# A change to a kernel

A Trainium2 kernel in raw Bass. Each change is traced through the code before it is run; then its result is given, and at the end why.

## The inputs

From the reference program:

~~~python
D_MODEL = 1024
BATCH = 1
SEQ = 128
DEPTH = 2
DEC_BATCH = 1
DEC_SEQ = 256
PAST_LEN = 128
GRID_W = 64
N_MIXERS = 2
N_HYENA_LAYERS = (DEPTH + 1) // 2
N_ATTN_LAYERS = DEPTH // 2
SHORT_CONV = 3
FILTER_HIDDEN = 64
N_BANDS = 16
POS_EMB_DIM = 1 + 2 * N_BANDS
DECAY_TARGET = 1e-2
FAST_DECAY_PCT = 0.3
SLOW_DECAY_PCT = 1.5
N_HEADS = 16
HEAD_DIM = D_MODEL // N_HEADS
WIN_ROWS = 8
WIN_COLS = 16
Q_BLOCK = 128
N_GROUPS = 4
EXPERTS_PER_GROUP = 4
N_EXPERTS = N_GROUPS * EXPERTS_PER_GROUP
TOP_K = 2
D_EXPERT = 512
DEEPNORM_ALPHA = (2 * DEPTH) ** 0.25
DEEPNORM_BETA = (8 * DEPTH) ** -0.25
LN_EPS = 1e-5
kernel_name = 'hybrid_hyena_natten_hmoe_diffusion_step'
~~~

The reference program's inputs, by name, type and shape:

~~~text
x_prompt: float32 [1, 128, 1024]
x_sample: float32 [1, 256, 1024]
cache_k: float32 [1, 1, 16, 128, 64]
cache_v: float32 [1, 1, 16, 128, 64]
c: float32 [1, 1024]
c_ctx: float32 [1024]
w_ada: float32 [2, 1024, 6144]
b_ada: float32 [2, 6144]
ln_g: float32 [2, 2, 1024]
ln_b: float32 [2, 2, 1024]
hy_w_in: float32 [1, 1024, 3072]
hy_b_in: float32 [1, 3072]
hy_conv_w: float32 [1, 3, 3072]
hy_conv_b: float32 [1, 3072]
hy_f_w1: float32 [1, 33, 64]
hy_f_b1: float32 [1, 64]
hy_f_w2: float32 [1, 64, 64]
hy_f_b2: float32 [1, 64]
hy_f_w3: float32 [1, 64, 2048]
hy_f_freq: float32 [1, 64]
hy_decay: float32 [1, 2048]
hy_d: float32 [1, 1024]
hy_w_out: float32 [1, 1024, 1024]
hy_b_out: float32 [1, 1024]
na_w_qkv: float32 [1, 1024, 3072]
na_b_qkv: float32 [1, 3072]
na_rpb: float32 [1, 16, 15, 31]
na_w_out: float32 [1, 1024, 1024]
na_b_out: float32 [1, 1024]
moe_w_group: float32 [2, 1024, 4]
moe_b_group: float32 [2, 4]
moe_w_expert: float32 [2, 1024, 16]
moe_b_expert: float32 [2, 16]
moe_w_up: float32 [2, 16, 1024, 1024]
moe_w_down: float32 [2, 16, 512, 1024]
~~~

## The kernel

This version passes the check below. Parts that the changes do not touch are left out, as marked.

~~~python
import math
from contextlib import ExitStack
import numpy as np
import concourse.bass as bass
from concourse import mybir
D = 1024
KT = D // 128
PROMPT, SAMPLE = 128, 256
TOK = PROMPT + SAMPLE
TT = TOK // 128
COND = [0, 1, 1]
DEPTH = 2
# ... lines 13 to 15 left out
PAIRS = HEADS // 2
EXPERTS, GROUPS, PER_GROUP = 16, 4, 4
FE = 512
SLOT_TOK = 32
MAX_NB = TOK // SLOT_TOK
MAX_BLOCKS = 2 * TOK // SLOT_TOK + EXPERTS
FH, FEAT = 64, 33
ALPHA = (2 * DEPTH) ** 0.25
# ... lines 24 to 26 left out
TILE_AT = [1, PROMPT + 2, PROMPT + 2 + 128]
NEG = -1.0e30
RING = 6
# ... lines 30 to 45 stand in the diff
            slots = [turn[s % len(turn)] for s in range(MOE_W)]
            turn, at = [s for s in slots[-len(turn):] if s < RING], 0
        else:
            slots = [turn[(at + s) % RING] for s in range(n)]
            at += n
        for slot in slots:
            loads[slot] = loads.get(slot, 0) + 1
            W_SLOT.append(slot)
            W_COUNT.append(loads[slot])
            W_PREV.append(last.get(slot))
            last[slot] = len(W_SLOT) - 1
place_weights()
def ending(l):
    return [(f"out{l}_00", 1), (f"out{l}_01", 1), (f"out{l}_10", 1), (f"xf{l}_0", 2), (f"out{l}_11", 1), (f"logit{l}_0", 1), (f"tok{l}_0", 2),
            (f"out{l}_20", 1), (f"xf{l}_1", 2), (f"out{l}_21", 1), (f"logit{l}_1", 1), (f"tok{l}_1", 2),
            (f"gf{l}", 1), (f"xf{l}_2", 2), (f"logit{l}_2", 1), (f"tok{l}_2", 2), (f"rank{l}", 1)]
G_AT = {}
_at = 0
# ... lines 64 to 73 stand in the diff
    shift = 0
    for first, fixed, bank in (("out0_00", "xf0_2", 4), ("xm1_0", "xm1_0", 0), ("out1_00", "xf1_2", 4)):
        if g >= G_AT[first]:
            shift = bank - G_AT[fixed] % 8
    return (g + shift) % 8
def ada_row(n):
    return 0 if n == 0 else 2 * n - 1
def ada_col(n, count):
# ... lines 82 to 85 left out
V_COLS = 312
MLP_W1, MLP_W2, MLP_COL = TOK, TOK + FH, TOK + 3 * FH
MLP_COLS = MLP_COL + 3
# ... lines 89 to 93 left out
def shape_constants():
# ... lines 95 to 101 left out
    cp, sp = tables(PROMPT)
# ... lines 103 to 124 left out
def side_by_side(A, feat, cols):
    vectors = np.concatenate([A[n].reshape(-1, 128) for n in ("b_ada", "c_ctx", "c")]
                             + [A["na_b_qkv"][0, 0:2 * D].reshape(-1, 128)]
                             + [A[n].reshape(-1, 128) for n in ("hy_b_in", "hy_conv_w", "hy_conv_b", "ln_g", "ln_b")])
    first = np.concatenate([vectors.T, np.eye(128, dtype=np.float32), cols], axis=1)
    mlp = np.zeros((128, MLP_COLS), np.float32)
    mlp[:FEAT, 0:TOK] = feat
    mlp[:FEAT, MLP_W1:MLP_W1 + FH] = A["hy_f_w1"][0]
    for half in range(2):
# ... lines 134 to 140 stand in the diff
    band = (col[None] >= start[:, None]) & (col[None] < start[:, None] + WIN_COLS)
    row = np.arange(ROWS)
    dr = row[None] - row[:, None] + WIN_ROWS - 1
    dc = np.clip(col[None] - col[:, None], 1 - WIN_COLS, WIN_COLS - 1) + WIN_COLS - 1
    table = np.concatenate([rpb.reshape(HEADS, -1), np.full((HEADS, 1), NEG, np.float32)], axis=1)
    where = dr[:, None, :, None] * (2 * WIN_COLS - 1) + dc[None, :, None, :]
    where = np.where(band[None, :, None, :], where, table.shape[1] - 1).reshape(2, 128, SAMPLE)
    laid = table[:, where].reshape(PAIRS, 2, 2, 128, SAMPLE).transpose(2, 0, 3, 1, 4)
    return np.ascontiguousarray(laid.reshape(2 * PAIRS, 128, 2, SAMPLE))
def build(nc, A, y_prompt, y_sample, new_k, new_v):
# ... lines 151 to 153 left out
    AX = mybir.AxisListType.X
    ctx = ExitStack()
    with ctx:
        origin = (nc.sbuf_base + 31) // 32 * 32
        def at(name, shape, offset, dt=f32):
            return nc.alloc_sbuf_tensor_at(name, shape, dt, offset=origin + offset)
        RA = RING * 16384
        RX0 = RA + 12288 + 12384
        RTOK = RX0 + 12384
        RK = RTOK + 12288
        RM = RK + 24576
        RS = RM + 15872
        ring = [at(f"ring{r}", [128, 4096], r * 16384) for r in range(RING)]
# ... lines 167 to 173 left out
        mlp = at("mlp", [128, MLP_COLS], RA)
# ... lines 175 to 195 left out
        rows = at("rows", [128, 3, D], RK)
# ... lines 197 to 202 left out
        P = at("P", [128, 3, 2, 384], RM + 4096)
# ... lines 204 to 245 left out
        gate = at("gate", [128, 2, D], o)
# ... lines 247 to 249 left out
        first = at("first", [128, V_COLS + 136], o); o += 4 * V_COLS + 544
        VT, ident, cols = first[:, 0:V_COLS], first[:, V_COLS:V_COLS + 128], first[:, V_COLS + 128:V_COLS + 136]
        mod = [at(f"mod{l}", [128, 48, 2], o + 384 * l) for l in range(2)]; o += 768
# ... lines 253 to 258 left out
        credit = at("credit", [128, 8], o); o += 32
        fold = at("fold", [128, 8, 2], o - 32 - 192)
        assert origin + o <= nc.sbuf_usable_end, (origin + o, nc.sbuf_usable_end)
        ps = [ctx.enter_context(nc.psum_tensor(f"bank{i}", [128, 512], f32)) for i in range(8)]
        def sem(name):
            return ctx.enter_context(nc.semaphore(name))
        w_loaded = [sem(f"w_loaded{r}") for r in range(RING + EXTRA)]
        expert_done = [sem(f"expert_done{l}") for l in range(DEPTH)]
        group_ready = sem("group_ready")
        evacuated = [sem(f"evacuated{b}") for b in range(8)]
        first_in, x_in, filt_in, rows_in, rows_moe_in, moe_in, att_in, dft_in = (
# ... lines 270 to 275 stand in the diff
        tmp_ready, Y_moved = sem("tmp_ready"), sem("Y_moved")
        ftmp_ready, hsum_ready = sem("ftmp_ready"), sem("hsum_ready")
        dabs_ready, guards_ready, z_ready, z_used, u_ready, Y_ready = (
            sem(n) for n in ("dabs_ready", "guards_ready", "z_ready", "z_used", "u_ready", "Y_ready"))
        var_ready, sd_ready, mean_ready, norm_done, ln_done, dve_step = (
            sem(n) for n in ("var_ready", "sd_ready", "mean_ready", "norm_done", "ln_done", "dve_step"))
        ex_ready, ex_done, M_ready, nb_ready, idx_ready = (
            sem(n) for n in ("ex_ready", "ex_done", "M_ready", "nb_ready", "idx_ready"))
        s_ready, max_ready, p_ready, rden_ready, t_ready, pv_done, o_evac, bias_in, pad_ready = (
            sem(n) for n in ("s_ready", "max_ready", "p_ready", "rden_ready", "t_ready", "pv_done", "o_evac",
                             "bias_in", "pad_ready"))
        pt_ready = [sem(f"pt_ready{i}") for i in range(2)]
        scaled = [sem(f"scaled{i}") for i in range(2)]
        bias_in = [sem(f"bias_in{i}") for i in range(3)]
        kv_out = sem("kv_out")
        spread_ready, spread_evac, wk_ready, acc_ready, eye_ready, affine_half, pool_ln, eps_ready = (
            sem(n) for n in ("spread_ready", "spread_evac", "wk_ready", "acc_ready", "eye_ready", "affine_half", "pool_ln", "eps_ready"))
        y_out = sem("y_out")
        slots_cleared = [sem(f"slots_cleared{l}") for l in range(DEPTH)]
        slots = [nc.dram_tensor(f"slots{l}", [(MAX_BLOCKS + 4) * SLOT_TOK, D], f32).ap() for l in range(DEPTH)]
        moe_sems = []
        for l in range(DEPTH):
            moe_sems.append({n: sem(f"{n}{l}") for n in (
# ... lines 299 to 303 left out
        def acc_spans(t):
            if t < 2:
                return [(acc_at(t, o), slice(256 * o, 256 * o + 256)) for o in range(4)]
# ... lines 307 to 312 stand in the diff
            eng.wait_ge(group_ready, g + 1)
        def wait_evacuated(eng, g):
            eng.wait_ge(evacuated[g % 8], g // 8 + 1)
        def wait_all_evacuated(eng, end):
            for g in range(end - 8, end):
                wait_evacuated(eng, g)
        @block.sync
        def _(sp):
            def last_group(j):
                for seg, _, _, count in COND_SEG:
                    if 0 <= j - W_AT[seg] < count:
                        return G_AT[seg] + ada_row(j - W_AT[seg])
                for l in range(DEPTH):
                    if 0 <= j - W_AT[f"out{l}"] < OUT_W:
                        return G_AT[f"out{l}_2{j - W_AT[f'out{l}']}"]
# ... lines 328 to 335 stand in the diff
                    return
                for l in range(DEPTH):
                    m = W_AT[f"moe{l}"]
# ... lines 339 to 344 stand in the diff
                sp.dma_start(w_view(i, k, 4096 // k), src.rearrange("(k p) n -> p k n", p=128)
                             ).then_inc(w_loaded[W_SLOT[i]], 16)
            def load_biases():
                sp.wait_ge(ln_done, TT * 2)
                for m in range(2 * PAIRS):
                    if m >= 3:
                        sp.wait_ge(max_ready, 2 * (PAIRS + m - 2))
                    sp.dma_start(bm[:, m % 3, :, 0:SAMPLE], A["na_bias"][m]).then_inc(bias_in[m % 3], 16)
            def experts(l):
                up, down = A["moe_w_up"][l], A["moe_w_down"][l]
                first = W_AT[f"moe{l}"]
                def piece(i, src):
                    sp.dma_start(w_view(i, 4, 1024), src.rearrange("o (k p) n -> p (o k) n", p=128)
                                 ).then_inc(w_loaded[W_SLOT[i]], 16)
                S = moe_sems[l]
                for i in range(MOE_W):
# ... lines 361 to 363 left out
                    if i < RING:
                        wait_slot_free(first + i)
                    elif i == RING:
                        sp.wait_ge(group_ready, G_AT[f"tok{l}_2"] + 2)
                        sp.wait_ge(ln_done, TT * (2 * l + 1))
                    elif i == RING + 3:
                        sp.wait_ge(S["slots_filled"], 96)
                        sp.wait_ge(S["gathered"], 3)
                    elif i == RING + 4:
                        sp.wait_ge(S["x_added"], 1)
                    elif i >= RING + EXTRA:
                        sp.wait_ge(expert_done[l], (i - RING - EXTRA) // 3 + 1)
                    piece(first + i, up[e:e + 1, c * 512:(c + 1) * 512, :] if c < 2 else down[e:e + 1, :, :])
            def rows_after_experts(l):
                sp.wait_ge(expert_done[l], EXPERTS - 1)
                for src, r in ((A["ln_g"][l, 1], 1), (A["ln_b"][l, 1], 2)):
                    sp.dma_start(rows_moe[:, r, :], bass.AP(src.tensor, src.offset, [[0, 128], [1, D]])).then_inc(rows_moe_in, 16)
            def cond(k):
# ... lines 382 to 387 stand in the diff
            for d in range(2):
                sp.dma_start(fw3[d * FH:(d + 1) * FH, :], A["hy_f_w3"][0][:, d * D:(d + 1) * D]).then_inc(filt_in, 16)
            cond(0)
            cond(1)
# ... lines 392 to 412 stand in the diff
            rows_after_experts(1)
            for t in (1, 2, 0):
                if t == 0:
                    sp.wait_ge(pool_ln, 1)
                else:
                    sp.wait_ge(ln_done, 3 * TT + t)
                dst = y_prompt[0] if t == 0 else y_sample[0, (t - 1) * 128:t * 128, :]
                sp.dma_start(dst, x[:, t, :]).then_inc(y_out, 16)
            sp.wait_ge(y_out, 48)
        @block.gpsimd
        def _(pool):
# ... lines 424 to 434 left out
            def clear_slots(l):
                pool.dma_start(slots[l].rearrange("(a p) d -> p a d", p=SLOT_TOK),
                               A["k_zero"].unsqueeze(1).to_broadcast([SLOT_TOK, MAX_BLOCKS + 4, D])).then_inc(slots_cleared[l], 16)
            pool.wait_ge(group_ready, G_AT["in_1"] + 4)
# ... lines 439 to 446 left out
            def load_rows(l, bias):
                row_to_all(rows[:, 0, :], bias, D).then_inc(rows_in, 16)
# ... lines 449 to 505 left out
        def _(pe):
# ... lines 507 to 512 left out
            def cond(name, l, n0, count):
                for n in range(count + 1):
                    if n < count:
                        i = W_AT[name] + n
                        out = bank(G_AT[name] + ada_row(n))
                        wait_weights(pe, i)
                        w = w_view(i, 8, 512)
                        for k in range(KT):
                            q = slice(32 * (k % 4), 32 * (k % 4) + 32)
                            last = mm(out[q, :], scond[:, k, :], w[:, k, :], k < 4, k >= 4)
                        last.then_inc(group_ready, 1)
                    if n >= 1:
                        out = bank(G_AT[name] + ada_col(n - 1, count))
                        wait_evacuated(pe, G_AT[name] + ada_row(n - 1))
                        for f in range(4):
                            last = mm(out[:, 2 * f:2 * f + 2],
                                      arow_at[l][:, (n0 + n - 1) % 2, f * 128:(f + 1) * 128], cond_sum[:])
                        last.then_inc(group_ready, 1)
            def gates(name, l, first_col, conds=(0, 1)):
                for c in conds:
                    for h in range(2):
                        g = G_AT[name] + 2 * (c - conds[0]) + h
                        out = bank(g)
                        for j in range(4):
                            col = mod[l][:, first_col + 4 * h + j, c:c + 1]
                            last = mm(out[:, j * 128:(j + 1) * 128], col.to_broadcast([128, 128]), ident[:])
                        last.then_inc(group_ready, 1)
# ... lines 540 to 593 left out
            wait_all_evacuated(pe, G_AT["xm0"] + KT)
            for s in range(IN_W):
# ... lines 596 to 598 left out
                for f in range(4):
                    out = bank(G_AT[f"in_{s}"] + f)
                    for k in range(KT):
                        last = mm(out[:, 0:TOK], w[:, k, f * 128:(f + 1) * 128], hT0[:, k, :], k == 0, k == KT - 1)
                    last.then_inc(group_ready, 1)
                if s == 0:
                    pe.wait_ge(dft_in, 32)
                    for q in range(3):
# ... lines 607 to 613 stand in the diff
            for n in range(6):
# ... lines 615 to 621 stand in the diff
                out = bank(G_AT["inv"] + j)
                js = slice(j * 128, (j + 1) * 128)
                mm(out[:, 0:128], Y[:, 0, 0, js], Cpi, True, False)
# ... lines 625 to 631 left out
            pe.wait_ge(mod_ready, 2)
            gates("gm0", 0, 16)
            wait_all_evacuated(pe, G_AT["out0_00"])
            def project_out(l, src):
# ... lines 636 to 643 left out
                def turn(t):
# ... lines 645 to 650 left out
                def logits(t):
                    out = bank(G_AT[f"logit{l}_{t}"])
                    for h in range(2):
                        wait_evacuated(pe, G_AT[f"xf{l}_{t}"] + h)
# ... lines 655 to 683 left out
            def moe(l):
# ... lines 685 to 713 left out
                first = W_AT[f"moe{l}"]
# ... lines 715 to 794 left out
            project_out(0, yT)
            moe(0)
            pe.wait_ge(norm_done, 2 * TT + 2)
# ... lines 798 to 812 stand in the diff
                    out = bank(G_AT["qk"] + 4 * s + f)
                    for k in range(KT):
# ... lines 815 to 821 stand in the diff
                    out = bank(G_AT["v"] + TT * h + t)
                    for k in range(KT):
                        last = mm(out[:, :], hT[:, k, t * 128:(t + 1) * 128], w[:, k, :], k == 0, k == KT - 1)
                    last.then_inc(group_ready, 1)
            for h in range(2):
                out = bank(G_AT["kctx"] + h)
# ... lines 828 to 833 stand in the diff
            def scores(u):
                t, j = divmod(u, PAIRS)
                if u >= 2:
# ... lines 837 to 885 left out
        def _(act):
            act.wait_ge(first_in, 16)
            act.wait_ge(scond_zero, 1)
            nc.scalar.activation(scond[:, :, 0:2].rearrange("p k c -> p c k"),
                                 VT[:, V_CC:V_CC + 16].rearrange("p (c k) -> p c k", c=2), ACT.Silu).then_inc(scond_ready, 1)
            def cond(name, l, n0, count):
                for n in range(count + 1):
                    if n < count:
                        g = G_AT[name] + ada_row(n)
                        wait_group(act, g)
                        nc.scalar.activation(arow_at[l][:, (n0 + n) % 2, :], ps[bank_of(g)][:, :], ACT.Copy
                                             ).then_inc(evacuated[g % 8], 1)
                    if n >= 1:
                        g = G_AT[name] + ada_col(n - 1, count)
                        f = 4 * (n0 + n - 1)
                        wait_group(act, g)
                        nc.scalar.activation(mod[l][:, f:f + 4, :].rearrange("p f c -> p (f c)"), ps[bank_of(g)][:, 0:8],
                                             ACT.Copy).then_inc(evacuated[g % 8], 1)
# ... lines 904 to 910 left out
            nc.scalar.activation(mh2[:], marg[:], ACT.Sin).then_inc(mh_ready, 1)
            decays(1)
            cond(*COND_SEG[0])
# ... lines 914 to 919 stand in the diff
                    wait_group(act, g)
                    nc.scalar.activation(K[:, q, 1, h * 512:(h + 1) * 512], ps[bank_of(g)][:, :], ACT.Copy).then_inc(evacuated[g % 8], 1)
            def modulate_odd(name, l, shift, scale, dst=hT):
                for j in range(1, KT, 2):
                    g = G_AT[name] + j
                    wait_group(act, g)
                    for c, (a, b) in enumerate(((0, PROMPT), (PROMPT, TOK))):
                        last = nc.scalar.activation(dst[:, j, a:b], ps[bank_of(g)][:, a:b], ACT.Identity,
                                                    bias=mod[l][:, shift + j, c:c + 1], scale=mod[l][:, scale + j, c:c + 1])
                    last.then_inc(evacuated[g % 8], 1)
            act.wait_ge(mod_ready, 1)
# ... lines 931 to 934 left out
            for n in range(24):
# ... lines 936 to 939 left out
                for a, b, at_ in SEQ_AT:
                    last = nc.scalar.activation(zt[:, n % 2, at_:at_ + b - a], ps[bank_of(g)][:, a:b], ACT.Identity,
                                                bias=VT[:, V_BIN + n:V_BIN + n + 1])
                last.then_inc(evacuated[g % 8], 1)
                if n == 3:
# ... lines 945 to 952 stand in the diff
                g = G_AT["ut"] + n
# ... lines 954 to 960 stand in the diff
                nc.scalar.activation(sd[:, 0, t:t + 1], mv[:, t, 1:2], ACT.Sqrt, bias=credit[:, 7:8]).then_inc(sd_ready, 1)
                act.wait_ge(mean_ready, TT * n + t + 1)
                if n % 2 == 1 and t == 0:
                    act.wait_ge(var_ready, TT * n + 2)
                spans = [(x[:, t, hs], hs) for hs in (slice(0, 512), slice(512, 1024))] if n % 2 == 0 else acc_spans(t)
                for i, (src, cs) in enumerate(spans):
                    ins = nc.scalar.activation(x[:, t, cs], src, ACT.Identity, bias=sd[:, 2, t:t + 1], scale=sd[:, 0, t:t + 1])
                    if len(spans) == 2 or i % 2 == 1:
                        ins.then_inc(norm_done, 1)
            def modulate_upper(name, l, shift, scale, t):
# ... lines 971 to 976 left out
                last.then_inc(evacuated[g % 8], 1)
            def rows_of(l, t):
                for h in range(2):
                    g = G_AT[f"tok{l}_{t}"] + h
                    wait_group(act, g)
                    nc.scalar.activation(tok[:, t, :].rearrange("a (j m p) -> a m j p", j=4, m=KT)[:, 4 * h:4 * h + 4, :, :],
                                         ps[bank_of(g)][:, :].rearrange("a (m j p) -> a m j p", m=4, j=4), ACT.Copy
                                         ).then_inc(evacuated[g % 8], 1)
            def moe(l):
# ... lines 986 to 995 left out
                nc.scalar.activation(gate_s[:].rearrange("p c n -> p (c n)"), ps[bank_of(g)][:, :], ACT.Copy).then_inc(evacuated[g % 8], 1)
# ... lines 997 to 1009 left out
                def load_rows(n, b):
                    act.wait_ge(S["xgT_ready"], n - 1)
                    for j in range(4):
                        act.dma_start(group_row[b][32 * j:32 * j + 32, :],
                                      slots[l][bass.ds(n * SLOT_TOK, SLOT_TOK), 256 * j:256 * j + 256]).then_inc(S[f"rows{b}_in"], 16)
                def gated(g):
                    act.wait_ge(S["up_ready"], g + 1)
                    nc.scalar.activation(sa[:], ps[0][:, 0:128], ACT.Silu).then_inc(S["sa_ready"], 1)
# ... lines 1018 to 1043 left out
                if l == 0:
                    modulate_upper("xm1_0", 1, 0, 8, 0)
                normalize(2 * l + 1, 2)
                if l == 0:
                    modulate_upper("xm1_1", 1, 0, 8, 1)
                    modulate_upper("xm1_2", 1, 0, 8, 2)
# ... lines 1050 to 1055 stand in the diff
                nc.scalar.activation(kT[:, j, :], ps[bank_of(g)][:, 0:TOK], ACT.Identity,
                                     bias=VT[:, V_BQK + KT + j:V_BQK + KT + j + 1]).then_inc(evacuated[g % 8], 1)
            for g in (G_AT["v"], G_AT["v"] + TT):
# ... lines 1059 to 1061 left out
            for h in range(2):
                g = G_AT["kctx"] + h
                wait_group(act, g)
                nc.scalar.activation(kst[:, h * 512:(h + 1) * 512], ps[bank_of(g)][:, :], ACT.Copy).then_inc(evacuated[g % 8], 1)
            for h in range(2):
                wait_evacuated(act, G_AT["kctx"] + h)
# ... lines 1068 to 1070 left out
            def exponentials(u):
                for i in range(2):
                    m = slice(2 * u + i, 2 * u + i + 1)
                    act.wait_ge(max_ready, 2 * u + i + 1)
                    if u < PAIRS:
                        if u >= 3 and i == 0:
                            act.wait_ge(t_ready, u - 2)
                        ins = nc.scalar.activation(P[:, u % 3, i, 0:128], ps[2 * (u % 2) + i][:, 0:128], ACT.Exp,
                                                   bias=nmax[:, m], accum_out=den[:, m])
                    else:
                        ins = nc.scalar.activation(P[:, u % 3, i, :], P[:, u % 3, i, :], ACT.Exp, bias=nmax[:, m],
                                                   scale=-1.0, accum_out=den[:, m])
                    ins.then_inc(p_ready, 1)
# ... lines 1084 to 1088 left out
                nc.scalar.activation(PT[:, u % 2, 0, 0:n], ps[4][:, 0:n], ACT.Copy).then_inc(pt_ready[0], 1)
            for n in range(units + 2):
                if n < units:
# ... lines 1092 to 1097 stand in the diff
        def _(dve):
            v = nc.vector
            steps = [0]
            def link(ins):
                steps[0] += 1
                ins.then_inc(dve_step, 1)
                dve.wait_ge(dve_step, steps[0])
            v.memset(scond[:], 0.0).then_inc(scond_zero, 1)
            v.memset(credit[:, 7:8], LN_EPS).then_inc(eps_ready, 1)
            dve.wait_ge(first_in, 16)
# ... lines 1108 to 1115 stand in the diff
                for a in (8, 32):
                    if first <= a < to:
                        link(v.tensor_scalar_add(mod[l][:, a:a + 8, :], mod[l][:, a:a + 8, :], 1.0))
                        if (l, a) != (0, 8):
                            norm = 8 * (2 * l if a == 32 else 2 * l - 1)
                            ln_g, ln_b = (VT[:, at_ + norm:at_ + norm + 8].unsqueeze(2).to_broadcast([128, 8, 2]) for at_ in (V_LNG, V_LNB))
# ... lines 1122 to 1127 stand in the diff
            c2 = float(np.round((two_pi - c1) * 2 ** 20) / 2 ** 20)
            c3 = float(np.float32(two_pi - c1 - c2))
            magic = float(1.5 * 2 ** 23)
            for n in range(2):
                g = G_AT[f"mlp{n}"]
# ... lines 1133 to 1135 left out
                v.tensor_scalar(arg, ps[bank_of(g)][p, 0:TOK], fcol[p, n:n + 1], fcol[p, 2:3], ALU.add, ALU.mult
                                ).then_inc(evacuated[g % 8], 1)
# ... lines 1138 to 1147 left out
            for t in range(TT):
                dve.wait_ge(decay_ready, t + 1)
                for h in range(2):
# ... lines 1151 to 1155 left out
                    for d in range(2):
                        wait_group(dve, g + d)
                        v.tensor_tensor(ftmp[n % 2][:, d, :], ps[bank_of(g + d)][:, :],
                                        decay[:, t, d * D + h * 512:d * D + (h + 1) * 512], ALU.mult
                                        ).then_inc(evacuated[(g + d) % 8], 1)
                    wait_evacuated(dve, g)
                    wait_evacuated(dve, g + 1)
                    v.memset(credit[:, 0:2], 0.0).then_inc(ftmp_ready, 2)
# ... lines 1164 to 1176 left out
            def gates(name):
                for n in range(4):
                    g = G_AT[name] + n
                    wait_group(dve, g)
                    v.tensor_copy(gate[:, n // 2, (n % 2) * 512:(n % 2 + 1) * 512], ps[bank_of(g)][:, :]).then_inc(evacuated[g % 8], 1)
            def modulate_even(name, l, shift, scale, dst=hT):
                for j in range(0, KT, 2):
# ... lines 1184 to 1188 left out
                    last.then_inc(evacuated[g % 8], 1)
            dve.wait_ge(mod_ready, 1)
# ... lines 1191 to 1193 left out
            for n in range(24):
# ... lines 1195 to 1198 left out
                W = PAD - 2
# ... lines 1200 to 1204 left out
                v.scalar_tensor_tensor(out=dst, in0=z[:, 2:2 + W], scalar=tap[2], in1=a[:, 1:1 + W],
                                       op0=ALU.mult, op1=ALU.add).then_inc(z_used, 1)
# ... lines 1207 to 1211 left out
                if part == 2:
                    ins = v.tensor_tensor(uT[:, j, 1:1 + W], uT[:, j, 1:1 + W], a[:, 1:1 + W], ALU.mult)
                    if j == KT - 1:
# ... lines 1215 to 1220 stand in the diff
                gc = G_AT[f"dft{n}"]
                wait_group(dve, gc)
                wait_group(dve, gc + 1)
# ... lines 1224 to 1226 left out
                link(v.tensor_tensor(Y[:, q, 0, hs], uc[:, :], K[:, q, 0, hs], ALU.mult))
                v.tensor_tensor(ytmp[n % 2][:, 0, :], us[:, :], K[:, q, 1, hs], ALU.mult).then_inc(tmp_ready, 1)
                v.tensor_tensor(Y[:, q, 1, hs], uc[:, :], K[:, q, 1, hs], ALU.mult).then_inc(evacuated[gc % 8], 1)
                dve.wait_ge(evacuated[gc % 8], gc // 8 + 1)
                v.tensor_tensor(ytmp[n % 2][:, 1, :], us[:, :], K[:, q, 0, hs], ALU.mult).then_inc(evacuated[(gc + 1) % 8], 1)
                wait_evacuated(dve, gc + 1)
                if h == 0:
                    v.memset(credit[:, 5:6], 0.0).then_inc(tmp_ready, 1)
                    v.tensor_tensor(Y[:, q, 1, hs], Y[:, q, 1, hs], ytmp[n % 2][:, 1, :], ALU.add).then_inc(Y_ready, 1)
# ... lines 1236 to 1243 stand in the diff
                g = G_AT["inv"] + j
                wait_group(dve, g)
                for a, b, at_ in SEQ_AT:
# ... lines 1247 to 1257 stand in the diff
            def center(n, t):
                dve.wait_ge(sd_ready, TT * n + t + 1)
                link(v.reciprocal(sd[:, 0, t:t + 1], sd[:, 0, t:t + 1]))
                v.tensor_scalar(sd[:, 2, t:t + 1], mv[:, t, 0:1], sd[:, 0, t:t + 1], -1.0, ALU.mult, ALU.mult
                                ).then_inc(mean_ready, 1)
            def affine_g(t, r):
                link(v.tensor_tensor(x[:, t, :], x[:, t, :], r[:, 1, :], ALU.mult))
            def affine_b(t, r):
                v.tensor_tensor(x[:, t, :], x[:, t, :], r[:, 2, :], ALU.add).then_inc(ln_done, 1)
            def modulate_lower(name, l, shift, scale, t):
# ... lines 1268 to 1273 left out
                last.then_inc(evacuated[g % 8], 1)
            def add_logits(l, t):
# ... lines 1276 to 1278 left out
                ins = v.tensor_tensor(Lg[:, t, :], ps[bank_of(g)][:, 0:20], br[:], ALU.add)
                ins.then_inc(evacuated[g % 8], 1)
                dve.wait_ge(evacuated[g % 8], g // 8 + 1)
# ... lines 1282 to 1320 left out
            def moe(l):
# ... lines 1322 to 1397 left out
                def group(g, rows_sem, count, src):
                    dve.wait_ge(S["sa_ready"], g + 1)
                    v.tensor_tensor(he[:], sa[:], ps[0][:, 128:256], ALU.mult).then_inc(S["he_ready"], 1)
                    dve.wait_ge(S["he_ready"], g + 1)
                    v.transpose(heT[:], he[:]).then_inc(S["heT_ready"], 1)
                    dve.wait_ge(rows_sem, count)
                    turned(src[:])
                    dve.wait_ge(S["srow_ready"], g + 1)
                    v.scalar_tensor_tensor(out=ohk[:], in0=pos_all[:, 0, :], scalar=srow[:], in1=wk_all[:, 0, :],
                                           op0=ALU.is_equal, op1=ALU.mult).then_inc(S["ohk_ready"], 1)
                    dve.wait_ge(S["combined"], g * 2 + 2)
                    v.scalar_tensor_tensor(out=ohT[:].rearrange("p t n -> p (t n)"), in0=pos_all[:, 1, :], scalar=srow[:],
                                           in1=wk_all[:, 1, :], op0=ALU.is_equal, op1=ALU.mult).then_inc(S["ohk_ready"], 1)
# ... lines 1411 to 1422 left out
                for t in range(TT):
                    spans = acc_spans(t)
                    for i, (src, _) in enumerate(spans):
# ... lines 1426 to 1428 left out
                        center(2 * l + 1, t - 1)
                center(2 * l + 1, 2)
            residual(0)
# ... lines 1432 to 1442 stand in the diff
                affine_g(t, rows_moe)
                affine_b(t, rows_moe)
            for j in range(KT):
                g = G_AT["qk"] + j
# ... lines 1447 to 1452 stand in the diff
                h, t = divmod(n, TT)
# ... lines 1454 to 1459 stand in the diff
                for i in range(2):
                    S, m = ps[2 * (u % 2) + i], nmax[:, 2 * u + i:2 * u + i + 1]
                    if u < PAIRS:
                        ins = v.reduce_max(m, S[:, 0:PROMPT], AX, negate=True)
                    else:
# ... lines 1465 to 1468 left out
                        ins = v.tensor_tensor_reduce(P[:, u % 3, i, :], S[:, 0:384], bm[:, (u - PAIRS) % 3, i, :], -1.0, 3.0e38,
                                                     ALU.add, ALU.min, m)
                    ins.then_inc(max_ready, 1)
# ... lines 1472 to 1530 left out
~~~

## The check

Each version is built for the chip and then run in the instruction-level simulator with its race detector on. The run must end, and the outputs must be finite and agree with the reference within bounds. A version can fail by a data race, a semaphore race, a deadlock, NaN or inf, wrong values, a read of memory that it has not written, or a refusal by the build. The simulator fills memory that was never written with NaN and refuses most reads of bytes that still belong to an earlier tile. The race detector takes semaphore waits and drains, with what follows from them, as order. Queue order serves between TensorE's matmuls and transposes, except in the row-tile case below; on another engine it does not order a compute instruction's write after an earlier compute instruction's read, whatever the distance. It also counts as data races, when nothing orders them, two engines on one PSUM bank and 32-partition quadrant, reads included; two matmuls from different row tiles of one tiling mode into one bank and quadrant; and two Pool instructions in which different Q7 cores both read or both write the same 16 partitions, the cores being counted from each operand's start partition. A wait on an engine's compute instruction covers its earlier compute instructions. Most reads of SBUF or PSUM bytes last written under another tensor's name are refused, padding included.

## Change 1, to the kernel above

~~~diff
--- before.py
+++ after.py
@@ -30,16 +30,21 @@
 EXTRA = 5
 ADA_W, IN_W, OUT_W, QKV_W = 12, 6, 2, 6
 MOE_W = 3 * EXPERTS
-COND_SEG = [("cond0", 0, 0, 1), ("cond1", 0, 1, 1), ("cond2", 0, 2, 2),
-            ("cond3", 0, 4, 3), ("cond4", 0, 7, 3), ("cond5", 0, 10, 2), ("cond6", 1, 0, 3), ("cond7", 1, 3, 3), ("cond8", 1, 6, 3),
-            ("cond9", 1, 9, 1), ("cond10", 1, 10, 1), ("cond11", 1, 11, 1)]
+COND_SEG = [("cond0", 0, 0, 1), ("cond1", 0, 1, 1), ("cond2", 0, 2, 2), ("cond3", 0, 11, 1),
+            ("cond4", 1, 0, 1), ("cond5", 1, 1, 1), ("cond6", 1, 2, 1), ("cond7", 1, 3, 1)]
+DOTS = [[4, 5, 6, 7, 8, 9, 10], [4, 5, 6, 7, 8, 9, 10, 11]]
+DOT_ROWS = [4 * len(pieces) for pieces in DOTS]
+LOAD_ORDER = ["cond0", "cond1", "cond2", "in_0", "sb0", "dot0_4", "in_1", "dot0_5", "dot0_6", "in_2", "dot0_7", "in_3", "dot0_8",
+              "in_4", "dot0_9", "cond3", "in_5", "dot0_10", "cond4", "cond5", "cond6", "cond7", "out0", "moe0",
+              "sb1", "qkv_0", "dot1_4", "dot1_5", "qkv_1", "dot1_6", "dot1_7", "qkv_2", "dot1_8", "dot1_9", "qkv_3", "dot1_10", "dot1_11",
+              "qkv_4", "qkv_5", "out1", "moe1"]
+PIECES = {"cond2": 2, "out0": OUT_W, "out1": OUT_W, "moe0": MOE_W, "moe1": MOE_W}
 W_AT, W_SLOT, W_COUNT, W_PREV = {}, [], [], []
 def place_weights():
     turn, last, loads = list(range(RING)), {}, {}
     at = 0
-    for name, n in ([("cond0", 1), ("cond1", 1), ("cond2", 2)]
-                    + [p for s in range(IN_W) for p in ((f"in_{s}", 1), (f"cond{3 + s}", COND_SEG[3 + s][3]))]
-                    + [("cond9", 1), ("cond10", 1), ("cond11", 1), ("out0", OUT_W), ("moe0", MOE_W), ("qkv", QKV_W), ("out1", OUT_W), ("moe1", MOE_W)]):
+    for name in LOAD_ORDER:
+        n = PIECES.get(name, 1)
         W_AT[name] = len(W_SLOT)
         if name.startswith("moe"):
             turn = turn[at % RING:] + turn[:at % RING] + [RING + s for s in range(EXTRA)]
@@ -64,10 +69,10 @@
 for _name, _n in [("mlp0", 1), ("mlp1", 1), ("filt0", 4), ("cond0", 2), ("filt1", 4), ("cond1", 2), ("filt2", 4), ("cond2", 4),
                   ("xm0", 8),
                   *[p for s in range(IN_W) for p in ((f"in_{s}", 4), *([(f"filtK{q}", 4) for q in range(3)] if s == 0 else []),
-                                                     (f"cond{3 + s}", 2 * COND_SEG[3 + s][3]))],
-                  ("ut", 6), ("dft0", 2), ("dft1", 2), ("cond9", 2), ("dft2", 2), ("dft3", 2), ("cond10", 2),
-                  ("dft4", 2), ("dft5", 2), ("cond11", 2), ("inv", 8), ("gm0", 4), *ending(0),
-                  ("xm1_0", 2), ("xm1_1", 2), ("gm1a", 2), ("xm1_2", 2), ("gm1b", 2), ("qk", 16), ("v", 6), ("kctx", 2), *ending(1)]:
+                                                     *([(f"cond{s - 1}", 2)] if s >= 4 else []))],
+                  ("ut", 6), ("dft0", 2), ("dft1", 2), ("cond5", 2), ("dft2", 2), ("dft3", 2), ("cond6", 2),
+                  ("dft4", 2), ("dft5", 2), ("cond7", 2), ("inv", 8), ("gm0", 4), *ending(0),
+                  ("xm1_0", 2), ("xm1_1", 2), ("xm1_2", 2), ("qk", 16), ("v", 6), ("kctx", 2), ("gm1a", 2), ("gm1b", 2), *ending(1)]:
     G_AT[_name] = _at
     _at += _n
 def bank_of(g):
@@ -134,7 +139,9 @@
         mlp[0:FH, MLP_W2 + half * FH:MLP_W2 + (half + 1) * FH] = A["hy_f_w2"][0]
     for i, n in enumerate(("hy_f_b1", "hy_f_b2", "hy_f_freq")):
         mlp[:, MLP_COL + i] = np.tile(A[n][0], 2)
-    return {"k_first": np.ascontiguousarray(first, np.float32), "k_mlp": mlp}
+    rows = {f"k_ada{l}": np.ascontiguousarray(A["w_ada"][l][:, 512 * DOTS[l][0]:512 * DOTS[l][-1] + 512].T) for l in range(DEPTH)}
+    conds = np.concatenate([A["c_ctx"].reshape(-1), A["c"].reshape(-1)])
+    return {"k_first": np.ascontiguousarray(first, np.float32), "k_mlp": mlp, "k_cond": np.ascontiguousarray(conds, np.float32), **rows}
 def neighbour_bias(rpb):
     col = np.arange(GRID_W)
     start = np.clip(col - WIN_COLS // 2, 0, GRID_W - WIN_COLS)
@@ -270,6 +277,7 @@
             sem(n) for n in ("first_in", "x_in", "filt_in", "rows_in", "rows_moe_in", "moe_in", "att_in", "dft_in"))
         scond_ready, mod_ready, scond_zero = sem("scond_ready"), sem("mod_ready"), sem("scond_zero")
         cond_sum_ready = sem("cond_sum_ready")
+        sb_ready, dot_done = sem("sb_ready"), sem("dot_done")
         marg_ready, mh_ready, decay_ready, taps_ready = (
             sem(n) for n in ("marg_ready", "mh_ready", "decay_ready", "taps_ready"))
         mlp_in, dabs_in, hdif_ready = sem("mlp_in"), sem("dabs_in"), sem("hdif_ready")
@@ -307,6 +315,8 @@
             return [(ps[6 + h][:, :], slice(512 * h, 512 * h + 512)) for h in range(2)]
         def w_view(i, k, n):
             return ring[W_SLOT[i]][:, :].rearrange("p (k n) -> p k n", k=k)
+        def cond_rows(l):
+            return ring[W_SLOT[W_AT[f"sb{l}"]]]
         def wait_weights(eng, i):
             eng.wait_ge(w_loaded[W_SLOT[i]], 16 * W_COUNT[i])
         def wait_group(eng, g):
@@ -328,8 +338,9 @@
                 for s in range(IN_W):
                     if j == W_AT[f"in_{s}"]:
                         return G_AT[f"in_{s}"] + 3
-                s = j - W_AT["qkv"]
-                return G_AT["qk"] + 4 * s + 3 if s < 4 else G_AT["v"] + TT * (s - 4) + TT - 1
+                for s in range(QKV_W):
+                    if j == W_AT[f"qkv_{s}"]:
+                        return G_AT["qk"] + 4 * s + 3 if s < 4 else G_AT["v"] + TT * (s - 4) + TT - 1
             def wait_slot_free(i):
                 j = W_PREV[i]
                 if j is None:
@@ -339,6 +350,13 @@
                     if m <= j < m + MOE_W:
                         sp.wait_ge(expert_done[l], (j - m) // 3 + 1)
                         return
+                    if j == W_AT[f"sb{l}"]:
+                        sp.wait_ge(dot_done, len(DOTS[0]) + l * len(DOTS[1]))
+                        return
+                    for r, n in enumerate(DOTS[l]):
+                        if j == W_AT[f"dot{l}_{n}"]:
+                            sp.wait_ge(dot_done, l * len(DOTS[0]) + r + 1)
+                            return
                 sp.wait_ge(group_ready, last_group(j) + 1)
             def load(i, src, k):
                 wait_slot_free(i)
@@ -382,6 +400,23 @@
                 seg, l, n0, count = COND_SEG[k]
                 for n in range(count):
                     load(W_AT[seg] + n, A["w_ada"][l][:, (n0 + n) * 512:(n0 + n + 1) * 512], 8)
+            def load_named(name):
+                kind, _, n = name.partition("_")
+                if name.startswith("cond"):
+                    cond(int(name[4:]))
+                elif kind == "in":
+                    load(W_AT[name], A["hy_w_in"][0][:, int(n) * 512:(int(n) + 1) * 512], 8)
+                elif kind == "qkv":
+                    load(W_AT[name], A["na_w_qkv"][0][:, int(n) * 512:(int(n) + 1) * 512], 8)
+                elif kind.startswith("dot"):
+                    l = int(kind[3:])
+                    r = 512 * (int(n) - DOTS[l][0])
+                    load(W_AT[name], A[f"k_ada{l}"][r:r + 512, :], 4)
+                else:
+                    i = W_AT[name]
+                    wait_slot_free(i)
+                    sp.dma_start(ring[W_SLOT[i]][:, 0:2 * D], bass.AP(A["k_cond"].tensor, A["k_cond"].offset, [[0, 128], [1, 2 * D]])
+                                 ).then_inc(w_loaded[W_SLOT[i]], 16)
             sp.dma_start(first[:], A["k_first"]).then_inc(first_in, 16)
             sp.dma_start(mlp[:], A["k_mlp"]).then_inc(mlp_in, 16)
             sp.dma_start(dabs[:], bass.AP(A["hy_decay"].tensor, A["hy_decay"].offset, [[0, 128], [1, 2 * D]])).then_inc(dabs_in, 16)
@@ -392,21 +427,18 @@
             cond(2)
             sp.dma_start(x[:, 0, :], A["x_prompt"][0]).then_inc(x_in, 16)
             sp.dma_start(x[:, 1:3, :], A["x_sample"][0].rearrange("(t p) d -> p t d", p=128)).then_inc(x_in, 16)
-            for s in range(IN_W):
-                load(W_AT[f"in_{s}"], A["hy_w_in"][0][:, s * 512:(s + 1) * 512], 8)
-                if s == 0:
+            for name in LOAD_ORDER[LOAD_ORDER.index("in_0"):LOAD_ORDER.index("out0")]:
+                load_named(name)
+                if name == "in_0":
                     sp.dma_start(dft[:], A["k_dft"]).then_inc(dft_in, 16)
                     sp.dma_start(skip[:], bass.AP(A["hy_d"].tensor, A["hy_d"].offset, [[0, 128], [1, D]])).then_inc(dft_in, 16)
-                cond(3 + s)
-            for k in (9, 10, 11):
-                cond(k)
             for s in range(OUT_W):
                 load(W_AT["out0"] + s, A["hy_w_out"][0][:, s * 512:(s + 1) * 512], 8)
             experts(0)
-            for s in range(QKV_W):
-                if s == 3:
+            for name in LOAD_ORDER[LOAD_ORDER.index("sb1"):LOAD_ORDER.index("out1")]:
+                if name == "qkv_1":
                     rows_after_experts(0)
-                load(W_AT["qkv"] + s, A["na_w_qkv"][0][:, s * 512:(s + 1) * 512], 8)
+                load_named(name)
             for s in range(OUT_W):
                 load(W_AT["out1"] + s, A["na_w_out"][0][:, s * 512:(s + 1) * 512], 8)
             experts(1)
@@ -607,7 +639,8 @@
                         for h in range(2):
                             out = [bank(G_AT[f"filtK{q}"] + 2 * h + r) for r in range(2)]
                             spectrum_into(out, q, h, hsum, hdif)
-                cond(*COND_SEG[3 + s])
+                if s >= 4:
+                    cond(*COND_SEG[s - 1])
             pe.wait_ge(u_ready, 1)
             to_tokens("ut", lambda j, t: uT[:, j, TILE_AT[t]:TILE_AT[t] + 128])
             wait_all_evacuated(pe, G_AT["dft0"])
@@ -615,7 +648,7 @@
                 out = [bank(G_AT[f"dft{n}"] + r) for r in range(2)]
                 spectrum_into(out, n // 2, n % 2, tok, tok)
                 if n % 2 == 1:
-                    cond(*COND_SEG[9 + n // 2])
+                    cond(*COND_SEG[5 + n // 2])
             pe.wait_ge(Y_ready, 3)
             pe.wait_ge(Y_moved, 9)
             for j in range(KT):
@@ -798,15 +831,13 @@
             turn_tile("xm1_0", x_block, 0)
             pe.wait_ge(norm_done, 2 * TT + 4)
             turn_tile("xm1_1", x_block, 1)
-            gates("gm1a", 1, 16, (0,))
             pe.wait_ge(norm_done, 2 * TT + 6)
             turn_tile("xm1_2", x_block, 2)
-            gates("gm1b", 1, 16, (1,))
             for t in range(TT):
                 for h in range(2):
                     wait_evacuated(pe, G_AT[f"xm1_{t}"] + h)
             for s in range(4):
-                i = W_AT["qkv"] + s
+                i = W_AT[f"qkv_{s}"]
                 wait_weights(pe, i)
                 w = w_view(i, 8, 512)
                 for f in range(4):
@@ -815,7 +846,7 @@
                         last = mm(out[:, 0:TOK], w[:, k, f * 128:(f + 1) * 128], hT[:, k, :], k == 0, k == KT - 1)
                     last.then_inc(group_ready, 1)
             for h in range(2):
-                i = W_AT["qkv"] + 4 + h
+                i = W_AT[f"qkv_{4 + h}"]
                 wait_weights(pe, i)
                 w = w_view(i, 8, 512)
                 for t in range(TT):
@@ -828,6 +859,9 @@
                 for j in range(4):
                     last = nc.tensor.transpose(out[:, j * 128:(j + 1) * 128], kT[:, 4 * h + j, 0:128], ident[:])
                 last.then_inc(group_ready, 1)
+            pe.wait_ge(mod_ready, 3)
+            gates("gm1a", 1, 16, (0,))
+            gates("gm1b", 1, 16, (1,))
             wait_all_evacuated(pe, G_AT["out1_00"])
             pe.wait_ge(att_in, 48)
             units = TT * PAIRS
@@ -914,6 +948,10 @@
             decays(2)
             cond(*COND_SEG[1])
             cond(*COND_SEG[2])
+            def condition_rows(l):
+                wait_weights(act, W_AT[f"sb{l}"])
+                both = cond_rows(l)[:, 0:2 * D]
+                nc.scalar.activation(both, both, ACT.Silu).then_inc(sb_ready, 1)
             def spectrum_sin(q):
                 for h in range(2):
                     g = G_AT[f"filtK{q}"] + 2 * h + 1
@@ -945,8 +983,10 @@
                     act.wait_ge(taps_ready, 3)
                     for q in range(3):
                         spectrum_sin(q)
-                if n % 4 == 3:
-                    cond(*COND_SEG[3 + n // 4])
+                if n == 2:
+                    condition_rows(0)
+                if n % 4 == 3 and n > 16:
+                    cond(*COND_SEG[n // 4 - 1])
             act.wait_ge(z_used, 24)
             act.wait_ge(u_ready, 1)
             for n in range(6):
@@ -954,7 +994,7 @@
                 wait_group(act, g)
                 nc.scalar.activation(tok[:, n // 2, (n % 2) * 512:(n % 2 + 1) * 512], ps[bank_of(g)][:, :], ACT.Copy
                                      ).then_inc(evacuated[g % 8], 1)
-            for k in (9, 10, 11):
+            for k in (5, 6, 7):
                 cond(*COND_SEG[k])
             def normalize(n, t):
                 act.wait_ge(var_ready, TT * n + t + 1)
@@ -1050,6 +1090,7 @@
             act.wait_ge(eps_ready, 1)
             act.wait_ge(mod_ready, 2)
             moe(0)
+            condition_rows(1)
             for j in range(KT):
                 g = G_AT["qk"] + KT + j
                 wait_group(act, g)
@@ -1092,6 +1133,7 @@
                     exponentials(n)
                 if n >= 2:
                     turned(n - 2)
+            act.wait_ge(mod_ready, 3)
             moe(1)
             act.wait_ge(kv_out, 32)
         @block.vector
@@ -1108,8 +1150,9 @@
             v.tensor_reduce(cond_sum[:], ident[:].rearrange("p (j m) -> p m j", m=32)[:, 0:2, :], AX, ALU.add
                             ).then_inc(cond_sum_ready, 1)
             def cond_done(l, first, to, seg):
-                name, _, _, count = seg
-                wait_all_evacuated(dve, G_AT[name] + 2 * count)
+                if seg is not None:
+                    name, _, _, count = seg
+                    wait_all_evacuated(dve, G_AT[name] + 2 * count)
                 link(v.tensor_tensor(mod[l][:, first:to, :], mod[l][:, first:to, :],
                                      VT[:, V_ADA + 48 * l + first:V_ADA + 48 * l + to].unsqueeze(2
                                      ).to_broadcast([128, to - first, 2]), ALU.add))
@@ -1122,6 +1165,23 @@
                             link(v.tensor_tensor(fold[:], mod[l][:, a:a + 8, :], ln_b, ALU.mult))
                             link(v.tensor_tensor(mod[l][:, a - 8:a, :], mod[l][:, a - 8:a, :], fold[:], ALU.add))
                             link(v.tensor_tensor(mod[l][:, a:a + 8, :], mod[l][:, a:a + 8, :], ln_g, ALU.mult))
+            def dot_row(l, r):
+                p, q = divmod(r, 4)
+                n = DOTS[l][p]
+                i = W_AT[f"dot{l}_{n}"]
+                if r == 0:
+                    dve.wait_ge(sb_ready, l + 1)
+                if q == 0:
+                    wait_weights(dve, i)
+                scratch = cond_rows(l)[:, 2 * D:3 * D]
+                for c in range(2):
+                    ins = v.tensor_tensor_reduce(scratch, w_view(i, 4, D)[:, q, :], cond_rows(l)[:, c * D:(c + 1) * D], 1.0, 0.0,
+                                                 ALU.mult, ALU.add, mod[l][:, 4 * n + q, c:c + 1])
+                    if q == 3 and c == 1:
+                        ins.then_inc(dot_done, 1)
+                        dve.wait_ge(dot_done, l * len(DOTS[0]) + p + 1)
+                    else:
+                        link(ins)
             dve.wait_ge(mlp_in, 16)
             two_pi = 2.0 * math.pi
             c1 = float(np.float32(6.28125))
@@ -1215,6 +1275,9 @@
                         ins.then_inc(u_ready, 1)
                     else:
                         link(ins)
+                if n >= 3:
+                    for r in range(DOT_ROWS[0] * (n - 3) // 21, DOT_ROWS[0] * (n - 2) // 21):
+                        dot_row(0, r)
             for n in range(6):
                 q, h = divmod(n, 2)
                 hs = slice(h * 512, (h + 1) * 512)
@@ -1236,8 +1299,8 @@
                     dve.wait_ge(Y_ready, q + 1)
                 else:
                     v.memset(credit[:, 5:6], 0.0).then_inc(tmp_ready, 1)
-            cond_done(0, 16, 48, COND_SEG[5])
-            cond_done(1, 0, 48, COND_SEG[11])
+            cond_done(0, 16, 48, COND_SEG[3])
+            cond_done(1, 0, 16, COND_SEG[7])
             v.memset(credit[:, 4:5], 0.0).then_inc(mod_ready, 1)
             dve.wait_ge(mod_ready, 2)
             for j in range(KT):
@@ -1247,11 +1310,6 @@
                     last = v.tensor_tensor(yT[:, j, a:b], ps[bank_of(g)][:, a:b], x0T[:, j, at_:at_ + b - a], ALU.mult)
                 last.then_inc(evacuated[g % 8], 1)
             gates("gm0")
-            def gates_b():
-                for n in range(2):
-                    g = G_AT["gm1b"] + n
-                    wait_group(dve, g)
-                    v.tensor_copy(gate[:, 1, n * 512:(n + 1) * 512], ps[bank_of(g)][:, :]).then_inc(evacuated[g % 8], 1)
             def spread_of(n, t, spans):
                 link(v.bn_aggr(mv[:, t, :], st[:, t, 0:spans, :].rearrange("p a b -> p (a b)")))
                 v.memset(credit[:, 6:7], 0.0).then_inc(var_ready, 1)
@@ -1432,11 +1490,6 @@
             moe(0)
             for t in range(TT):
                 modulate_lower(f"xm1_{t}", 1, 0, 8, t)
-            for n in range(2):
-                g = G_AT["gm1a"] + n
-                wait_group(dve, g)
-                v.tensor_copy(gate[:, 0, n * 512:(n + 1) * 512], ps[bank_of(g)][:, :]).then_inc(evacuated[g % 8], 1)
-            gates_b()
             dve.wait_ge(rows_moe_in, 32)
             for t in range(TT):
                 wait_group(dve, G_AT[f"xm1_{t}"] + 1)
@@ -1447,6 +1500,12 @@
                 wait_group(dve, g)
                 v.tensor_scalar(qT[:, j, :], ps[bank_of(g)][:, 0:TOK], VT[:, V_BQK + j:V_BQK + j + 1], DH ** -0.5,
                                 ALU.add, ALU.mult).then_inc(evacuated[g % 8], 1)
+                for r in (2 * j, 2 * j + 1):
+                    dot_row(1, r)
+            for r in range(2 * KT, DOT_ROWS[1]):
+                dot_row(1, r)
+            cond_done(1, 16, 48, None)
+            v.memset(credit[:, 4:5], 0.0).then_inc(mod_ready, 1)
             dve.wait_ge(att_in, 48)
             for n in range(6):
                 g = G_AT["v"] + n
@@ -1454,6 +1513,11 @@
                 hs = slice(h * 512, (h + 1) * 512)
                 wait_group(dve, g)
                 v.tensor_tensor(tok[:, t, hs], ps[bank_of(g)][:, :], bv[:, hs], ALU.add).then_inc(evacuated[g % 8], 1)
+            for c, name in enumerate(("gm1a", "gm1b")):
+                for h in range(2):
+                    g = G_AT[name] + h
+                    wait_group(dve, g)
+                    v.tensor_copy(gate[:, c, h * 512:(h + 1) * 512], ps[bank_of(g)][:, :]).then_inc(evacuated[g % 8], 1)
             units = TT * PAIRS
             def maximum(u):
                 dve.wait_ge(s_ready, u + 1)
~~~

### Trace

1. Hunks, in order.
- Tables: `COND_SEG` shrinks to eight segments. `DOTS`, `DOT_ROWS`, `LOAD_ORDER` and `PIECES` are new, and `place_weights` walks `LOAD_ORDER`, its non-moe entries over ring slots 0..5.
- Group table: the cond groups thin out, and gm1a/gm1b move after kctx.
- Host: `k_ada0`, `k_ada1` and `k_cond` are new.
- Semaphores: `sb_ready` and `dot_done` are new; `cond_rows(l)` names the ring slot of `sb{l}`.
- SP: `last_group` uses `qkv_{s}`. `wait_slot_free` gains sb and dot branches. `load_named` replaces the explicit loads.
- PE: cond only for s>=4, then segments 5..7; the gm1 gates move after kctx behind `mod_ready` 3.
- ACT: `condition_rows` applies Silu in place in a ring slot; the cond calls are reindexed; a `mod_ready` 3 wait is added before `moe(1)`.
- DVE: `cond_done` accepts None; `dot_row` is new, called in the 24-trip loop, in the qT loop and in a loop after it; the gate copies move.

2. Ring slots. The non-moe branch is `slots = [turn[(at + s) % RING] for s in range(n)]` with `at += n`, starting from `turn = [0..5]` and RING = 6. By hand: cond0 takes slot 0, cond1 slot 1, cond2 (two pieces) slots 2 and 3, in_0 slot 4, sb0 slot 5. Then dot0_4 takes 0, in_1 1, dot0_5 2, dot0_6 3, in_2 4, dot0_7 5. No line skips a slot holding a long-lived tensor. So sb0 and dot0_7 share slot 5, and `W_PREV` of dot0_7 is the index of sb0.

3. Does sb0 outlive that turn? `dot_row(0, r)` reads `cond_rows(l)[:, c * D:(c + 1) * D]` for every row r of 0..27, so the contents of slot 5 are needed through all seven pieces 4..10. An overwrite would be wrong unless a wait prevents it, so the new wait decides.

4. The wait for dot0_7. `load` begins with `wait_slot_free(i)`, where j = sb0. In the l = 0 trip, `m <= j < m + MOE_W` is false, since sb0 lies before moe0. Then `if j == W_AT[f"sb{l}"]` holds and gives `sp.wait_ge(dot_done, len(DOTS[0]) + l * len(DOTS[1]))`, which is dot_done >= 7. The overwrite is therefore held back; what remains is whether 7 can be reached.

5. Who increments `dot_done`? Only `if q == 3 and c == 1: ins.then_inc(dot_done, 1)`, once per piece. Piece 4 makes it 1, piece 5 makes it 2, piece 6 makes it 3. Piece 7 starts at r = 12 with `if q == 0: wait_weights(dve, i)` on dot0_7, and that load is the one SP has not issued. The highest value possible is 3, against a wait for 7.

6. Could the DMA be issued by another stream, or SP go past the wait? The dot0 loads appear only in `load_named`, called for them from the SP loop over `LOAD_ORDER` from in_0 to out0. SP carries out its waits in its own instruction stream, so in_3, dot0_8 and all later loads stay unissued as well.

7. DVE by hand. Trip n = 3 runs rows range(0, 1), n = 4 runs range(1, 2), n = 5 runs range(2, 4). At n = 11 the range is 28*8//21 = 10 to 28*9//21 = 12, which ends piece 6 and leaves dot_done at 3. Trip n = 12 needs the output of in_3 (four groups per in piece), whose weights also stand behind the SP wait. Even if those came through, row 12 would wait for dot0_7. PE stops at in_3, and ACT follows it. The cycle is SP on `dot_done`, DVE on `w_loaded[5]`, closed with no timing freedom.

8. Does something fail before that? sb0 is the first load of slot 5, so it has no predecessor. ACT waits with `wait_weights(act, W_AT["sb0"])`, and DVE waits `sb_ready` 1 at r = 0. dot0_4 in slot 0 follows cond0 through `group_ready`; in_1 in slot 1 follows cond1 the same way; dot0_5 and dot0_6 follow the two cond2 pieces; in_2 follows in_0 through its last group. All of these can be met.

9. Is the scratch a race? `cond_rows(l)[:, 2 * D:3 * D]` lies in elements 2048..3071 of slot 5, past the 2048 that the sb0 DMA fills. Successive reduces write it, and each is followed by `link(ins)` or by a wait on `dot_done`, so consecutive writes are ordered. The result column `mod[0][:, 4 * n + q, c:c + 1]` covers columns 16..43, while ACT's cond segments write 0..15 and 44..47: disjoint. All operands are in SBUF on 128 partitions, and the call has the argument shape of the existing `tensor_tensor_reduce`.

10. Group table. The printed PE, ACT and DVE orders agree with the new order up to in_2: in_0, filtK, in_1, in_2, with no cond between. ACT's `n % 4 == 3 and n > 16` gives n = 19 and 23, segments 3 and 4, matching PE's s = 4 and 5. This part is consistent.

11. Second layer, for completeness. After moe0, `at` is 0 with six slots in `turn`. sb1 takes index 0, qkv_0 1, dot1_4 2, dot1_5 3, qkv_1 4, dot1_6 5, dot1_7 0. The collision repeats: dot1_7 waits for dot_done 15 when at most 10 is reachable. It is never met, because layer 0 stops first.

12. Weighing. The cycle of steps 4 to 7 holds on every schedule: the load of dot0_7 waits for all seven pieces, of which dot0_7 is the fourth. No race or illegal operand was found ahead of it on the printed lines. The forecast is that the run cannot end, with SP waiting on `dot_done` at 3 of 7.

Verdict before the run: it deadlocks (chance of passing: 2 in 100).

### Result

The version deadlocked.

~~~text
DeadlockException: Deadlock detected!
simulate(): machine quiescent with 17 timeline(s) still parked — deadlock:
  core 0 I-182: parked on SemWait { wait: SyncWait { sync_type: semaphore, id: 135, ant_name: Some("dot_done"), wait_mode: sem_ge_imm, wait_value: Some(7), wait_reg: None }, receive_overhead_ns: 0 }
  core 0 I-499: parked on SemWait { wait: SyncWait { sync_type: semaphore, id: 143, ant_name: Some("tmp_ready"), wait_mode: sem_ge_imm, wait_value: Some(1), wait_reg: None }, receive_overhead_ns: 35 }
  core 0 I-6271: parked on SemWait { wait: SyncWait { sync_type: semaphore, id: 113, ant_name: Some("group_ready"), wait_mode: sem_ge_imm, wait_value: Some(55), wait_reg: None }, receive_overhead_ns: 4 }
  core 0 I-7343: parked on SemWait { wait: SyncWait { sync_type: semaphore, id: 120, ant_name: Some("evacuated6"), wait_mode: sem_ge_imm, wait_value: Some(7), wait_reg: None }, receive_overhead_ns: 7 }
[cut]
~~~

## Trying a fix

Steps 4 to 7 found this fault: I-182 is SP before the load of dot0_7, `dot_done` wanted at 7 with 3 reachable. `group_ready` 55 and `evacuated6` 7 both name group 54, the first of in_3. Step 11 gives the layer 1 twin; placement must hold both sb slots.

~~~diff
--- before.py
+++ after.py
@@ -43,5 +43,5 @@
 def place_weights():
     turn, last, loads = list(range(RING)), {}, {}
-    at = 0
+    at, held = 0, None
     for name in LOAD_ORDER:
         n = PIECES.get(name, 1)
@@ -52,6 +52,13 @@
             turn, at = [s for s in slots[-len(turn):] if s < RING], 0
         else:
-            slots = [turn[(at + s) % RING] for s in range(n)]
-            at += n
+            slots = []
+            while len(slots) < n:
+                if turn[at % RING] != held:
+                    slots.append(turn[at % RING])
+                at += 1
+            if name.startswith("sb"):
+                held = slots[0]
+            elif name in [f"dot{l}_{DOTS[l][-1]}" for l in range(DEPTH)]:
+                held = None
         for slot in slots:
             loads[slot] = loads.get(slot, 0) + 1
~~~

The sb0 slot stays reserved through dot0_10, so dot0_7 takes slot 0 and needs only `dot_done` 1, reached in trip 5. First reuse of slot 5 is cond6, after all seven pieces. In layer 1, out1 first reuses the sb1 slot, after `dot_done` 15. Every intermediate wait can be met with five circulating slots. The remaining risk is a hidden fault, chiefly `fold`, which aliases unprinted storage and is now written in layer 1. Passing is somewhat more likely than not. Chance of passing: 66 in 100.

The patched version passed the check.

The pass confirms that the run now ends with outputs within bounds; the version was not run on a chip. The patch cures the cycle in both layers: the reservation also covers sb1. It gives up one rotating slot, so five circulate while the dot pieces load. The `fold` risk rested on left-out storage lines and did not show. The moe branch does not consult `held`; `LOAD_ORDER` releases it first.

## Why change 1 failed

The rule comes from the code: a load must not wait on a count that needs that load, or needs a load queued behind it in the same in-order stream. Before the change no tensor had to outlive a turn of the ring, and each slot waited only on the use of work already loaded. A chip would hang too, since the debugging page of the Trainium skill names unsatisfiable semaphore waits as a cause of hangs.

The trace in hindsight. The forecast was right. Steps 4 and 5 decided it: a wait for 7 against a highest value of 3. The message shows the wait value 7; the 3 comes from the count.

Step 7 is false in "DVE on `w_loaded[5]`": row 12 is called only at the end of trip n = 12, whose input is in_3's first group, so DVE stops earlier. The same step had already said that the trip needs in_3. Its row ranges recount correctly.

Step 11's second cycle (15 wanted, 10 reachable) recounts correctly. It was never reached in the failing run, and the patched version lacks it, since `held` covers sb1 as well. Step 10 rested partly on left-out lines at the start of the loop bodies.

To carry over. When a long-lived tensor enters a rotating ring of load slots, compute which load next receives its slot, and check that the release count which that load awaits can be reached without it or any load queued behind it.
